# A change to a kernel

A Trainium2 kernel in raw Bass. Each change is traced through the code before it is run; then its result is given, and at the end why.

## The inputs

From the reference program:

~~~python
D_MODEL = 1024
BATCH = 1
SEQ = 128
DEPTH = 1
DEC_BATCH = 1
DEC_SEQ = 512
PAST_LEN = 128
GRID_W = 64
ROPE_BASE = 10000.0
EPS = 1e-6
NEG_INF = -1e30
Q_BLOCK = 128
A_HEADS = 4
A_HEAD_DIM = 64
A_V_DIM = 2 * A_HEAD_DIM
A_WIDTH = A_HEADS * A_V_DIM
B_HEADS = 8
B_KV_HEADS = 2
B_GROUP = B_HEADS // B_KV_HEADS
B_HEAD_DIM = 64
B_WIDTH = B_HEADS * B_HEAD_DIM
WINDOW = 128
QA_COLS = A_HEADS * 2 * A_HEAD_DIM
KA_COLS = A_HEADS * 2 * A_HEAD_DIM
VA_COLS = A_WIDTH
QB_COLS = B_WIDTH
KB_COLS = B_KV_HEADS * B_HEAD_DIM
VB_COLS = B_KV_HEADS * B_HEAD_DIM
GATE_COLS = 2 * D_MODEL
IN_COLS = QA_COLS + KA_COLS + VA_COLS + QB_COLS + KB_COLS + VB_COLS + GATE_COLS
N_GROUPS = 4
EXPERTS_PER_GROUP = 8
N_EXPERTS = N_GROUPS * EXPERTS_PER_GROUP
TOP_K = 2
D_EXPERT = 512
MOE_BLOCK = 128
kernel_name = "hybrid_diffattn_swa_hmoe_dit_step"
_drawn_inputs = setup_inputs
def setup_inputs(seed: int = 0) -> dict:
    key = jax.random.key(seed)
    ks = iter(jax.random.split(key, 40))
    f = jnp.float32
    def nrm(shape, scale=1.0):
        return jax.random.normal(next(ks), shape, f) * scale
    def gain(shape):
        return 1.0 + nrm(shape, 0.05)
    D = D_MODEL
    return {
        'x_prompt': nrm((BATCH, SEQ, D)),
        'x_sample': nrm((DEC_BATCH, DEC_SEQ, D)),
        'c': nrm((DEC_BATCH, D)),
        'cache_diff_k': nrm((DEC_BATCH, DEPTH, PAST_LEN, A_HEADS, 2, A_HEAD_DIM)),
        'cache_diff_v': nrm((DEC_BATCH, DEPTH, PAST_LEN, A_HEADS, A_V_DIM)),
        'cache_swa_k': nrm((DEC_BATCH, DEPTH, PAST_LEN, B_KV_HEADS, B_HEAD_DIM)),
        'cache_swa_v': nrm((DEC_BATCH, DEPTH, PAST_LEN, B_KV_HEADS, B_HEAD_DIM)),
        'c_ctx': nrm((D,)),
        'w_ada': nrm((DEPTH, D, 6 * D), 0.5 * D ** -0.5),
        'b_ada': nrm((DEPTH, 6 * D), 0.01),
        'g_pre_mix': gain((DEPTH, D)),
        'g_post_mix': gain((DEPTH, D)),
        'g_pre_ffn': gain((DEPTH, D)),
        'g_post_ffn': gain((DEPTH, D)),
        'w_in': nrm((DEPTH, D, IN_COLS), D ** -0.5),
        'lam_q1': nrm((DEPTH, A_HEAD_DIM), 0.1),
        'lam_k1': nrm((DEPTH, A_HEAD_DIM), 0.1),
        'lam_q2': nrm((DEPTH, A_HEAD_DIM), 0.1),
        'lam_k2': nrm((DEPTH, A_HEAD_DIM), 0.1),
        'g_diff_head': gain((DEPTH, A_V_DIM)),
        'sink': nrm((DEPTH, B_HEADS), 0.5),
        'w_proj_a': nrm((DEPTH, A_WIDTH, D), A_WIDTH ** -0.5),
        'w_proj_b': nrm((DEPTH, B_WIDTH, D), B_WIDTH ** -0.5),
        'w_out': nrm((DEPTH, D, D), D ** -0.5),
        'w_router_group': nrm((DEPTH, D, N_GROUPS), D ** -0.5),
        'b_router_group': nrm((DEPTH, N_GROUPS), 0.01),
        'w_router_expert': nrm((DEPTH, D, N_EXPERTS), D ** -0.5),
        'b_router_expert': nrm((DEPTH, N_EXPERTS), 0.01),
        'w_e1': nrm((DEPTH, N_EXPERTS, D, D_EXPERT), D ** -0.5),
        'w_e3': nrm((DEPTH, N_EXPERTS, D, D_EXPERT), D ** -0.5),
        'w_e2': nrm((DEPTH, N_EXPERTS, D_EXPERT, D), D_EXPERT ** -0.5),
    }
def setup_inputs(seed=0):
    import zlib
    import numpy as np
    out = dict(_drawn_inputs(seed))
    spreads = {}
    factors = {'g_post_ffn': 3.918, 'lam_k2': 2.694, 'sink': 8.0, 'b_router_expert': 3.017}
    for name, (base, spread) in spreads.items():
        noise = np.random.default_rng([zlib.crc32(name.encode()), seed]).standard_normal(out[name].shape)
        drawn = base * np.exp(spread * noise) if base else spread * noise
        out[name] = __import__('jax').numpy.asarray(drawn.astype(out[name].dtype))
    for name, factor in factors.items():
        out[name] = (out[name] * factor).astype(out[name].dtype)
    return out
~~~

## The kernel

This version passes the check below. Parts that the changes do not touch are left out, as marked.

~~~python
from contextlib import ExitStack
import numpy as np
import concourse.bass as bass
from concourse import mybir
ALU = mybir.AluOpType
ACT = mybir.ActivationFunctionType
F32 = mybir.dt.float32
F32R = mybir.dt.float32r
BF16 = mybir.dt.bfloat16
I32 = mybir.dt.int32
U32 = mybir.dt.uint32
AX = mybir.AxisListType
P = 128
D = 1024
KD = D // P
CTX, LAT, PAST = 128, 512, 128
TOK = CTX + LAT
NT = TOK // P
NLT = LAT // P
AH, HD, AV = 4, 64, 128
# ... lines 21 to 25 left out
ROUNDS = TOK // P
UNIT = 4 * 512
NEG = -1e30
EPS = 1e-6
LAMBDA_INIT = 0.2
# ... lines 31 to 42 stand in the diff
    for i, (kind, _, _) in enumerate(units):
        if kind != "ada":
            split_no[i] = n
            n += 1
    return units, split_no
# ... lines 48 to 59 left out
def build(nc, t):
    units, split_no = schedule()
    NU, NS = len(units), len(split_no)
# ... lines 63 to 67 left out
    with ExitStack() as ctx:
        def sem(name):
            return ctx.enter_context(nc.semaphore(name))
        base = (nc.sbuf_base + 31) // 32 * 32
        place = [base]
        def at(name, cols, dt=F32, offset=None):
            size = cols * (2 if dt == BF16 else 4)
            where = place[0] if offset is None else offset
            if offset is None:
                place[0] += (size + 31) // 32 * 32
                assert place[0] <= nc.sbuf_usable_end, (name, place[0])
            return nc.alloc_sbuf_tensor_at(name, [P, cols], dt, offset=where)
# ... lines 80 to 85 left out
        att_base = place[0]
        qaT = at("qaT", AH * TOK)
        kaT = at("kaT", AH * NKT * P)
        qbT = at("qbT", BG * TOK)
        kbT = at("kbT", NKT * P)
        va = at("va", NKT * 512)
        vb = at("vb", NKT * P)
        att_end = place[0]
        yrow = at("yrow", NT * D, offset=att_base)
# ... lines 95 to 103 stand in the diff
        gprod = at("gprod", FE, offset=att_base + 3 * UNIT * 4 + 2 * D * 4 + FE * 4)
# ... lines 105 to 110 stand in the diff
        maskL = at("maskL", P, BF16)
        maskR = at("maskR", P, BF16)
        ident16 = at("ident16", P, BF16)
# ... lines 114 to 120 stand in the diff
        stat = at("stat", 64)
        half = at("half", 8)
# ... lines 123 to 126 left out
        nsink = at("nsink", BH)
        wr = at("wr", KD * NR)
# ... lines 129 to 135 stand in the diff
        rt = pt[:, 0:1024].rearrange("p (b n) -> p b n", b=2)
        ex = rows[:, 0:2 * 1280].rearrange("p (b n) -> p b n", b=2)
# ... lines 138 to 141 left out
        xrow = rows[:, :].rearrange("p (t n) -> p t n", t=NT)
        yr = yrow[:, :].rearrange("p (t n) -> p t n", t=NT)
        ah = act_hi[:, :].rearrange("p (k n) -> p k n", k=KD)
        al = act_lo[:, :].rearrange("p (k n) -> p k n", k=KD)
        qa_v = qaT[:, :].rearrange("p (h n) -> p h n", h=AH)
        ka_v = kaT[:, :].rearrange("p (h n) -> p h n", h=AH)
# ... lines 148 to 175 left out
        rround = rb("round_k", 2 * NT)
        rrhs = [rb(f"slot_values{k}", NT * ROUNDS * NE) for k in range(2)]
# ... lines 178 to 186 stand in the diff
                return raw_mix[:, slot * UNIT:(slot + 1) * UNIT].rearrange("p (k n) -> p k n", k=4)
            s = slot - RAW_MIX
            return raw_extra[:, s * UNIT:(s + 1) * UNIT].rearrange("p (k n) -> p k n", k=4)
        def whi(slot):
            return hi[:, slot * UNIT:(slot + 1) * UNIT].rearrange("p (k n) -> p k n", k=4)
        def wlo(slot):
            return lo[:, slot * UNIT:(slot + 1) * UNIT].rearrange("p (k n) -> p k n", k=4)
        psum = ctx.enter_context(nc.psum_tensor("psum", [P, 8 * 512], F32))
        def bank(b, n=1):
            return psum[:, b * 512:(b + n) * 512]
# ... lines 197 to 199 left out
        w_ada = t["w_ada"][0].rearrange("(k p) n -> p k n", p=P)
# ... lines 201 to 208 left out
        y_dst = [t["y_prompt"][0]] + [t["y_sample"][0, i * P:(i + 1) * P] for i in range(NLT)]
        new_ka = t["new_diff_k"][0, 0].rearrange("s h m d -> s (h m d)")
# ... lines 211 to 223 stand in the diff
        hi_done = sem("weight_hi_done")
        lo_done = sem("weight_lo_done")
        tile_mm = sem("tile_products_done")
# ... lines 227 to 233 stand in the diff
        xn_done = sem("x_normed")
        xt_done = sem("x_slice_transposed")
        hf_done = sem("h_slice_done")
        hh_done = sem("h_hi_done")
        hl_done = sem("h_lo_done")
        kc_tr = sem("cache_keys_transposed")
        kc_cp = sem("cache_keys_copied")
# ... lines 241 to 268 left out
        g_in = [sem(f"gate_slot{i}_landed") for i in range(2)]
# ... lines 270 to 326 left out
        def groups(i):
            kind, _, _, _, nk, _, _ = steps[i]
# ... lines 329 to 343 left out
        for n, (_, _, _, e) in enumerate(uses):
# ... lines 345 to 350 left out
        def s_view(i):
            kind, _, _, _, nk, _, _ = steps[i]
# ... lines 353 to 362 left out
        before = [sum(1 for n in range(NU) if n % RAW_MIX == s) for s in range(RAW_MIX)] + [0] * (RAW_MOE - RAW_MIX)
# ... lines 364 to 380 left out
        def attention_hi(ac, q):
            ac.wait_ge(pt_dve, emptied[use_no[("o", q, 0)]][1])
            ac.activation(ah[out_place(q)], of.rearrange("p (k n) -> p k n", k=4), ACT.Copy).then_inc(oh_done, 1)
        def attention_lo(ve, q):
# ... lines 385 to 388 left out
            if steps[last_step[q]][0] == "diff":
                ve.tensor_scalar(of, bank(6), gh[:, 0:1], None, ALU.mult).then_inc(pt_dve, 1)
# ... lines 391 to 393 left out
            ve.tensor_tensor(al[out_place(q)], of.rearrange("p (k n) -> p k n", k=4), ah[out_place(q)].bitcast(F32), ALU.subtract).then_inc(ol_done, 1)
        block = ctx.enter_context(nc.Block())
        @block.sync
        def _(sp):
            for i in range(16):
                src = t["c_ctx"] if i < 8 else t["c"][0]
                if i % 8 == 0:
                    sp.dma_start(vecs[i:i + 8, :], src.rearrange("(k p) -> k p", p=P)).then_inc(small_in, 16)
            sp.dma_start(vecs[16:64, :], t["b_ada"][0].rearrange("(k p) -> k p", p=P)).then_inc(small_in, 16)
            for i, name in enumerate(["g_pre_mix", "g_post_mix", "g_pre_ffn", "g_post_ffn"]):
                sp.dma_start(vecs[64 + 8 * i:72 + 8 * i, :], t[name][0].rearrange("(k p) -> k p", p=P)).then_inc(small_in, 16)
# ... lines 405 to 419 stand in the diff
                    sp.wait_ge(lo_done, wait)
                sp.dma_start(raw(slot), src).then_inc(raw_in[slot], 16)
# ... lines 422 to 434 left out
            def a_round(r):
                s0 = NS + 6 * NE * r
                first(r, 0)
                if r == 0:
                    sp.wait_ge(lo_done, NS)
                    sp.wait_ge(h2_out, 16 * NT)
                    sp.wait_ge(h2t_cp, 2 * NT)
                    sp.wait_ge(rl_done, 1)
# ... lines 443 to 453 left out
            sp.wait_ge(tab_done, 1)
# ... lines 455 to 458 left out
            sp.wait_ge(all_scattered, 1)
            for i in range(NT):
                sp.dma_start(raw_pair(i), y_d[2 * P * i:2 * P * (i + 1), :].rearrange("(p k) n -> p (k n)", k=2)).then_inc(yp_in[i], 16)
            for i in range(NT):
                sp.wait_ge(c_out, i + 1)
                sp.dma_start(y_dst[i], xrow[:, i, :]).then_inc(final_out, 16)
            sp.wait_ge(final_out, 16 * NT)
            sp.wait_ge(kv_out, 16 * 4)
        @block.gpsimd
        def _(po):
            chain = [0]
            def link(ins):
# ... lines 471 to 476 stand in the diff
            po.dma_start(sinkb[:, :], t["sink"][0].partition_broadcast(P)).then_inc(cache_in, 16)
# ... lines 478 to 482 left out
            po.dma_start(kcache[:, 0:512], t["cache_diff_k"][0, 0].rearrange("s h m d -> s (h m d)")).then_inc(cache_in, 16)
# ... lines 484 to 492 stand in the diff
            link(po.memset(maskL[:, :], 0.0))
            link(po.memset(maskR[:, :], 0.0))
            link(po.affine_select(out=maskL[:, :], in_=maskL[:, :], compare_op=ALU.is_ge, fill=NEG, base=0,
                                  pattern=[[1, P]], channel_multiplier=-1))
            link(po.affine_select(out=maskR[:, :], in_=maskR[:, :], compare_op=ALU.is_ge, fill=NEG, base=0,
                                  pattern=[[-1, P]], channel_multiplier=1))
            link(po.affine_select(out=upper16[:, :], in_=ones16[:, :], compare_op=ALU.is_gt, fill=0.0, base=0,
                                  pattern=[[1, P]], channel_multiplier=-1))
            link(po.iota(ci_i[:, :], pattern=[[1, P]], base=0, channel_multiplier=0))
            link(po.tensor_copy(cidx[:, :], ci_i[:, :]))
            link(po.tensor_copy(iota32[:, :], ci_i[:, 0:NE]))
            link(po.iota(tv_i[:, :], pattern=[[2 * P, NT], [1, 2]], base=1, channel_multiplier=2))
            po.tensor_copy(tokval[:, :], tv_i[:, :]).then_inc(const_made, 1)
# ... lines 506 to 512 stand in the diff
                if c == 2:
                    po.wait_ge(acc_free, 5 * c + 1)
                    po.dma_start(new_va, va_v[:, 1, :]).then_inc(kv_out, 16)
                elif c in (1, 4):
# ... lines 517 to 551 left out
            for q in range(NOUT):
# ... lines 553 to 557 left out
                po.tensor_tensor(o3, o3, stat[:, 24:28].unsqueeze(2).broadcast_to([P, AH, AV]), ALU.mult).then_inc(o_ready, 1)
# ... lines 559 to 627 left out
            rsqrt(stat[:, 8:8 + NT], stat[:, 0:NT], NT, 1.0 / D).then_inc(c_rs, 1)
        @block.scalar
        def _(ac):
            chain = [0]
            def link(ins):
                chain[0] += 1
                ins.then_inc(ac_link, 1)
                ac.wait_ge(ac_link, chain[0])
            def split_hi(s):
                n = unit_of_split[s]
                _, w = unit_src(n)
# ... lines 639 to 664 stand in the diff
                b = 5 if tr % 2 == 0 else 7
                ac.wait_ge(zt_done, tr + 1)
                key = P * i + (P if i else 0)
                if c == 4:
                    ac.activation(kbT[:, key:key + P], bank(b)[:, 0:P], ACT.Copy).then_inc(zt_cp, 1)
                else:
                    dst = {0: qa_v[:, :, i * P:(i + 1) * P], 1: ka_v[:, :, key:key + P], 3: qb_v[:, :, i * P:(i + 1) * P]}[c]
                    ac.activation(dst, bank(b).rearrange("p (h n) -> p h n", h=4), ACT.Copy).then_inc(zt_cp, 1)
                tr += 1
            for c in range(9):
                split_hi(2 * c + 2)
                for i in range(NT):
                    if c - 1 in (0, 1, 3, 4):
                        copy_transposed(c - 1, i)
                for i in range(NT):
                    ac.wait_ge(tile_mm, 5 * (2 * c + 1) + i + 1)
                    if c in (1, 3, 4, 5):
                        ac.wait_ge(rope_done, NT * {1: 0, 3: 1, 4: 2, 5: 3}[c] + i + 1)
                        if i == 0 and c in (3, 5):
# ... lines 684 to 686 left out
                    if c == 2:
                        ac.activation(va_v[:, 1 + i, :], bank(i), ACT.Copy).then_inc(acc_free, 1)
                    elif c == 4:
                        link(ac.activation(zs[:, i, 0:P], bank(i)[:, 0:P], ACT.Copy))
                        ac.activation(vb_v[:, 1 + i, :], bank(i)[:, P:2 * P], ACT.Copy).then_inc(acc_free, 1)
                    elif c >= 5:
                        ac.activation(zs[:, i, :], bank(i), ACT.Sigmoid).then_inc(acc_free, 1)
                    else:
                        ac.activation(zs[:, i, :], bank(i), ACT.Copy).then_inc(acc_free, 1)
# ... lines 696 to 698 left out
            def exponentials(i):
                kind, b, w = steps[i][0], i % 2, steps[i][4] * P
# ... lines 701 to 709 left out
                for m in range(2):
                    ac.activation(ex[:, b, m * w:(m + 1) * w], s_view(i)[:, m, :], ACT.Exp, bias=soft[:, 16 * b + m:16 * b + m + 1],
                                  scale=SCALE, accum_out=soft[:, 16 * b + 2 + m:16 * b + 3 + m]).then_inc(ex_done, 1)
# ... lines 713 to 716 left out
            for i in range(NSTEP):
                for j, g in enumerate(groups(i)):
# ... lines 719 to 725 left out
                    ac.activation(pt[:, (i % 2) * 1024 + 512:(i % 2) * 1024 + 512 + w], bank(6)[:, 0:w], ACT.Copy).then_inc(pt_act, 1)
# ... lines 727 to 732 left out
            for m in range(12):
                ac.wait_ge(b_tr, m + 1)
                ac.activation(br_v[:, m // 2, (m % 2) * 512:(m % 2) * 512 + 512], bank(5 + m % 2), ACT.Copy).then_inc(b_cp, 1)
# ... lines 736 to 785 left out
            def silu(n, s6):
                ac.wait_ge(moe_mm, s6)
                ac.wait_ge(moe_gp, n)
                ac.activation(gsil[:, :], bank(2), ACT.Silu).then_inc(moe_si, 1)
            def expert(r, e, par, pair, last):
# ... lines 791 to 796 left out
                for j in splits:
                    if (not last and j == 5) or (last and j == 3):
                        ac.wait_ge(moe_gt, n + 1)
                        ac.activation(act_hi[:, 2 * D:2 * D + FE], bank(4), ACT.Copy).then_inc(moe_gh, 1)
# ... lines 801 to 806 left out
            def y_half(n, par, s6, pair, last):
                ac.wait_ge(moe_mm, s6 + (5 if last else 7))
                ac.wait_ge(moe_sc[par], pair * 16)
                ac.activation(ysb[:, par * D:par * D + 512], bank(5), ACT.Copy).then_inc(moe_ya, 1)
# ... lines 811 to 826 left out
            for m in range(4):
# ... lines 828 to 830 left out
                ac.activation(br_v[:, m // 2, (m % 2) * 512:(m % 2) * 512 + 512], bank(m), ACT.Copy).then_inc(g2_cp, 1)
            for i in range(NT):
# ... lines 833 to 835 left out
                ac.activation(pt[:, 1024:2048], raw_pair(i)[:, 0:D], ACT.Square, accum_out=stat[:, i:i + 1]).then_inc(c_sq, 1)
        @block.tensor
        def _(pe):
            def product(out, k_list, w_hi, w_lo, a_hi, a_lo, first, stop):
                for x, (ka_, kw) in enumerate(k_list):
                    s = first and x == 0
                    e = stop and x == len(k_list) - 1
                    pe.matmul(out, a_hi(ka_), w_hi[:, kw, :], start=s, stop=False)
                    pe.matmul(out, a_hi(ka_), w_lo[:, kw, :], start=False, stop=False)
# ... lines 845 to 878 stand in the diff
                if tr < 2:
                    pe.wait_ge(kc_cp, 2)
# ... lines 881 to 884 left out
                for h in range(1 if c == 4 else 4):
                    ins = pe.transpose(bank(b)[:, h * P:(h + 1) * P], zr[:, i, h * P:(h + 1) * P], ident[:, :])
                ins.then_inc(zt_done, 1)
                tr += 1
            for c in range(9):
                w = 256 if c == 4 else 512
# ... lines 891 to 909 stand in the diff
                    if i >= 2:
                        pe.wait_ge(ex_done, EXC[i - 2])
                    elif i == 0:
                        pe.wait_ge(acc_free, 45)
                        pe.wait_ge(zt_cp, NTR)
                q = (qa_v if kind == "diff" else qb_v)[HD * m:HD * m + HD, h, tile * P:(tile + 1) * P]
                base_ = 3 * (i % 2) * 512
                if kind == "diff":
                    k0, n = runs[0]
                    col = base_ + m * (nk * P if nk > 1 else 512)
                    end, pieces = k0 + n * P, []
                    while k0 < end:
                        w = min(end - k0, 512 - col % 512)
                        pieces.append((col, k0, w))
                        col, k0 = col + w, k0 + w
# ... lines 925 to 928 left out
                else:
                    col = base_ + m * 512
# ... lines 931 to 949 left out
            for i in range(NSTEP):
                kind, tile, h, _, nk, vt, q = steps[i]
                b = i % 2
                w = nk * P
                for j, g in enumerate(groups(i)):
# ... lines 955 to 958 left out
                    src = ax[:, b, :] if kind == "diff" else ex[:, b, :]
# ... lines 960 to 988 left out
            for m in range(12):
                if m >= 2:
                    pe.wait_ge(b_cp, m - 1)
                for x in range(4):
                    col = (m // 2) * 8 + (m % 2) * 4 + x
# ... lines 994 to 1123 left out
            for m in range(4):
                for x in range(4):
                    col = 48 + (m // 2) * 8 + (m % 2) * 4 + x
# ... lines 1127 to 1129 left out
        def _(ve):
            chain = [0]
            def link(ins):
                chain[0] += 1
                ins.then_inc(ve_link, 1)
                ve.wait_ge(ve_link, chain[0])
            def split_lo(s):
                n = unit_of_split[s]
                _, w = unit_src(n)
                ve.wait_ge(hi_done, s + 1)
                ve.tensor_tensor(wlo(s % HL)[:, :, 0:w], raw(n % RAW_MIX)[:, :, 0:w], whi(s % HL)[:, :, 0:w].bitcast(F32), ALU.subtract).then_inc(lo_done, 1)
            ve.wait_ge(v_tr, 1)
            ve.tensor_copy(vT[:, 0:97], bank(7)[:, 0:97]).then_inc(v_cp, 1)
            ve.wait_ge(v_cp, 1)
# ... lines 1144 to 1165 stand in the diff
                k = {0: 0, 1: 1, 3: 2, 4: 3}[c]
                ve.wait_ge(acc_free, 5 * c + i + 1)
# ... lines 1168 to 1179 left out
                if c == 3:
                    for n in range(2):
                        link(ve.tensor_tensor(o[:, n], z[:, n], C.unsqueeze(1).broadcast_to([P, 4, HD]), ALU.mult))
                else:
                    link(ve.tensor_tensor(o.rearrange("p (h d) -> p h d", h=nh), z.rearrange("p (h d) -> p h d", h=nh),
                                          C.unsqueeze(1).broadcast_to([P, nh, HD]), ALU.mult))
                ve.wait_ge(rope_b, n_ + 1)
                of_ = zr[:, i, 0:w]
                ve.tensor_tensor(of_, of_, rt[:, n_ % 2, 0:w], ALU.add).then_inc(rope_done, 1)
# ... lines 1189 to 1200 stand in the diff
            link(ve.tensor_tensor(mr[:, 0], mc[:, 16:24, :], g8(72), ALU.mult))
            link(ve.tensor_scalar(mr[:, 1], mc[:, 32:40, :], 1.0, None, ALU.add))
            link(ve.tensor_tensor(mr[:, 1], mr[:, 1], g8(80), ALU.mult))
            link(ve.tensor_copy(mr[:, 2], mc[:, 24:32, :]))
            ve.tensor_tensor(mr[:, 3], mc[:, 40:48, :], g8(88), ALU.mult).then_inc(mod_done, 2)
            ve.wait_ge(cache_in, 16 * 14)
            for x in range(2):
                ve.tensor_tensor_reduce(osq[:, x * HD:(x + 1) * HD], lam[:, 2 * x * HD:(2 * x + 1) * HD], lam[:, (2 * x + 1) * HD:(2 * x + 2) * HD],
                                        1.0, 0.0, ALU.mult, ALU.add, lamv[:, x:x + 1]).then_inc(lam_part, 1)
            ve.wait_ge(lam_part, 2)
            ve.tensor_scalar(nsink[:, :], sinkb[:, :], -1.0, None, ALU.mult).then_inc(lam_sum, 1)
# ... lines 1212 to 1214 left out
            def maximum(i):
                kind, b = steps[i][0], i % 2
# ... lines 1217 to 1219 left out
                if kind == "diff":
                    ve.tensor_scalar(so[:, 0:2], so[:, 8:10], -SCALE, None, ALU.mult).then_inc(mx_done, 1)
                else:
# ... lines 1223 to 1225 left out
                    ve.tensor_tensor(so[:, 10:12], so[:, 0:2], ns, ALU.subtract).then_inc(mx_done, 1)
            def combine(i):
                kind, b, w = steps[i][0], i % 2, steps[i][4] * P
                so = soft[:, 16 * b:16 * b + 16]
                ve.wait_ge(ex_done, EXC[i])
                if kind == "diff":
# ... lines 1232 to 1236 left out
                    ve.scalar_tensor_tensor(ax[:, b, 0:w], ex[:, b, w:2 * w], so[:, 7:8], ax[:, b, 0:w], ALU.mult, ALU.add).then_inc(pa_done, 1)
# ... lines 1238 to 1242 left out
            def output(q):
# ... lines 1244 to 1247 left out
                if steps[i][0] == "diff":
                    ve.tensor_copy(orow[:, :], bank(7)).then_inc(o_cp, 1)
                    ve.wait_ge(o_cp, q + 1)
                    for h in range(AH):
                        a = orow[:, h * AV:(h + 1) * AV]
                        ve.tensor_tensor_reduce(osq[:, h * AV:(h + 1) * AV], a, a, 1.0, 0.0, ALU.mult, ALU.add, stat[:, 16 + h:17 + h]).then_inc(head_sum, 1)
                else:
                    ve.wait_ge(pa_done, i + 1)
                    o3 = orow[:, :].rearrange("p (h d) -> p h d", h=BH)
                    ve.tensor_tensor(o3, bank(7).rearrange("p (h d) -> p h d", h=BH),
                                     rr[:, 8 * (q % 2):8 * (q % 2) + 8].unsqueeze(2).broadcast_to([P, BH, HD]), ALU.mult).then_inc(o_cp, 1)
# ... lines 1259 to 1466 left out
~~~

## The check

Each version is built for the chip and then run in the instruction-level simulator with its race detector on. The run must end, and the outputs must be finite and agree with the reference within bounds. A version can fail by a data race, a semaphore race, a deadlock, NaN or inf, wrong values, a read of memory that it has not written, or a refusal by the build. The simulator fills memory that was never written with NaN and refuses most reads of bytes that still belong to an earlier tile.

## Change 1, to the kernel above

~~~diff
--- before.py
+++ after.py
@@ -31,12 +31,14 @@
 SCALE = HD ** -0.5
 NKT = 6
 RAW_MIX, RAW_MOE, HL = 3, 6, 3
+ADA_FIRST = [0, 2, 1, 3]
 def schedule():
-    units = [("ada", c, u) for c in range(4) for u in range(2)]
-    for c in range(9):
-        units += [("in", c, u) for u in range(2)]
-        if c < 8:
-            units += [("ada", 4 + c, u) for u in range(2)]
+    units = [("in", 0, 0), ("in", 0, 1)]
+    for s in range(1, 18):
+        if s <= 16:
+            units.append(("ada", 4 + (s - 1) // 2, (s - 1) % 2))
+        if s < 17:
+            units.append(("in", (s + 1) // 2, (s + 1) % 2))
     units += [("pa", 0, 0), ("pb", 0, 0), ("pa", 1, 0), ("pb", 1, 0)]
     units += [("out", n, u) for n in range(2) for u in range(2)]
     split_no, n = {}, 0
@@ -95,9 +97,6 @@
         brow = at("brow", 6 * D, offset=att_base + NT * D * 4)
         h2T = at("h2T", D, offset=att_base + (NT + 6) * D * 4)
         assert att_base + (NT + 7) * D * 4 <= att_end
-        scratch = at("scratch", 2 * D, offset=att_base)
-        hf = at("hf", 2 * TOK, offset=att_base + 2 * D * 4)
-        vecs = at("vecs", P, offset=att_base + (2 * D + 2 * TOK) * 4)
         raw_extra = at("raw_extra", (RAW_MOE - RAW_MIX) * UNIT, offset=att_base)
         xg = at("xg", 2 * D, offset=att_base + 3 * UNIT * 4)
         gsil = at("gsil", FE, offset=att_base + 3 * UNIT * 4 + 2 * D * 4)
@@ -105,6 +104,7 @@
         ysb = at("ysb", 2 * D, offset=att_base + 3 * UNIT * 4 + 2 * D * 4 + FE * 8)
         assert 3 * UNIT + 2 * D + 2 * FE + 2 * D <= (NT + 7) * D
         cosin = at("cosin", NLT * 2 * HD)
+        pt_base = place[0]
         pt = at("pt", 2 * 8 * P)
         ident = at("ident", P)
         ones_row = at("ones_row", P)
@@ -114,7 +114,9 @@
         upper16 = at("upper16", P, BF16)
         ones16 = at("ones16", P, BF16)
         vT = at("vT", P)
-        cs = at("cs", 2 * KD)
+        cs = at("silu_c_padded", KD * 32)
+        arow = at("modulation_row_parts", 512)
+        fold = at("fold_parts", 2)
         modc = at("modc", 48 * 2)
         modx = at("modx", 2 * KD * 2)
         modr = at("modr", 4 * 2 * KD)
@@ -129,7 +131,9 @@
         br = at("br", NR)
         cidx = at("cidx", P)
         soft = at("soft", 2 * 16)
+        orow_base = place[0]
         orow = at("orow", 512)
+        osq_base = place[0]
         osq = at("osq", 512)
         zs = rows[:, 0:NT * 512].rearrange("p (t n) -> p t n", t=NT)
         zr = rows[:, NT * 512:].rearrange("p (t n) -> p t n", t=NT)
@@ -178,9 +182,20 @@
         roc = rb("slot_onehot", 2 * P)
         iota32 = at("iota32", NE)
         rr = at("window_norms", 16)
-        ci_i = at("column_index", P, I32, offset=att_base)
-        tv_i = at("token_value", 2 * NT, I32, offset=att_base + P * 4)
-        kcache = at("cached_keys", 640, offset=att_base + (2 * D + 2 * TOK + P) * 4)
+        ci_i = at("column_index", P, I32, offset=osq_base)
+        tv_i = at("token_value", 2 * NT, I32, offset=osq_base + P * 4)
+        kcache = at("cached_keys", 640, offset=att_base + 4 * UNIT * 4)
+        hf = at("hf", 2 * TOK, offset=pt_base)
+        vecs = at("vecs", P, offset=orow_base)
+        hi_base, lo_base, ah_base, al_base = base + RAW_MIX * UNIT * 4, base + (RAW_MIX + HL) * UNIT * 4, base + (RAW_MIX + 2 * HL) * UNIT * 4, base + (RAW_MIX + 2 * HL) * UNIT * 4 + KD * TOK * 4
+        squares_a = at("squares_scratch_a", D, offset=ah_base)
+        squares_v = at("squares_scratch_v", D, offset=al_base)
+        xT = at("x_columns", KD * TOK, offset=al_base)
+        ada_slots = [at(f"ada_first{i}", UNIT, offset=att_base + i * UNIT * 4) for i in range(4)]
+        ada_slots.append(at("ada_first4", UNIT, offset=base + 2 * UNIT * 4))
+        ada_slots.append(at("ada_first5", UNIT, offset=ah_base + 4 * TOK * 4))
+        ada_slots.append(at("ada_first6", UNIT, offset=hi_base + 2 * UNIT * 4))
+        ada_slots.append(at("ada_first7", UNIT, offset=lo_base + 2 * UNIT * 4))
         tokval = at("tokval", 2 * NT)
         def raw(slot):
             if slot < RAW_MIX:
@@ -211,13 +226,28 @@
         new_va = t["new_diff_v"][0, 0].rearrange("s h e -> s (h e)")
         new_kb = t["new_swa_k"][0, 0].rearrange("s h d -> s (h d)")
         new_vb = t["new_swa_v"][0, 0].rearrange("s h d -> s (h d)")
+        def ada_bank(a):
+            return bank(6 + a % 2 if a < 4 else 6)
+        def ada_chunk(a):
+            return ADA_FIRST[a] if a < 4 else a
+        def first_piece(p):
+            return ada_slots[p][:, :].rearrange("p (k n) -> p k n", k=4)
         def unit_src(i):
             kind, c, u = units[i]
             w = 256 if (kind, c) == ("in", 4) else 512
             col = {"in": [QA, KA, VA, QB, KVB] + [GA + 512 * j for j in range(4)]}.get(kind, [512 * j for j in range(12)])[c]
             m = {"ada": w_ada, "in": w_in, "pa": w_pa, "pb": w_pb, "out": w_out}[kind]
             return m[:, 4 * u:4 * u + 4, col:col + w], w
+        def first_src(p):
+            col, u = 512 * ADA_FIRST[p // 2], p % 2
+            return w_ada[:, 4 * u:4 * u + 4, col:col + 512]
         small_in = sem("small_inputs_landed")
+        ada_in = [sem(f"first_ada_piece{i}_landed") for i in range(8)]
+        ident_made = sem("identity_made")
+        sq_v = sem("x_squares_done_by_vector")
+        xn_v = sem("x_normed_by_vector")
+        xt_v = sem("x_slice_copied_by_vector")
+        xt_a = sem("x_slice_copied_by_scalar")
         x_in = [sem(f"x_tile{i}_landed") for i in range(NT)]
         const_made = sem("constants_made")
         raw_in = [sem(f"raw_slot{i}_landed") for i in range(RAW_MOE)]
@@ -227,7 +257,11 @@
         v_tr = sem("vectors_transposed")
         v_cp = sem("vectors_copied")
         cs_done = sem("silu_c_done")
-        ada_mm = sem("ada_chunk_done")
+        ada_mm = sem("ada_piece_done")
+        ada_ev = sem("ada_rows_copied")
+        ada_col = sem("ada_columns_made")
+        mod_part = sem("modulation_part_done")
+        fold_done = sem("fold_made")
         mod_done = sem("modulation_columns_done")
         sq_done = sem("x_squares_done")
         rstd_done = sem("x_rstd_done")
@@ -405,15 +439,22 @@
             sp.dma_start(vecs[96:97, :], t["g_diff_head"]).then_inc(small_in, 16)
             for i in range(NT):
                 sp.dma_start(xrow[:, i, :], x_src[i]).then_inc(x_in[i], 16)
-            for n in range(NU):
-                if n >= RAW_MIX:
-                    kind, c, _ = units[n - RAW_MIX]
+            def load_unit(n):
+                if n == 2:
+                    sp.wait_ge(ada_mm, 5)
+                elif n >= RAW_MIX:
+                    kind, c, u = units[n - RAW_MIX]
                     if kind == "ada":
-                        sp.wait_ge(ada_mm, c + 1)
+                        sp.wait_ge(ada_mm, 2 * c + u + 1)
                     else:
                         sp.wait_ge(lo_done, split_no[n - RAW_MIX] + 1)
                 src, w = unit_src(n)
                 sp.dma_start(raw(n % RAW_MIX)[:, :, 0:w], src).then_inc(raw_in[n % RAW_MIX], 16)
+            load_unit(0)
+            for p in range(4, 8):
+                sp.dma_start(first_piece(p), first_src(p)).then_inc(ada_in[p], 16)
+            for n in range(1, NU):
+                load_unit(n)
             last = [max(n for n in range(NU) if n % RAW_MIX == s) for s in range(RAW_MIX)]
             def load(src, slot, wait):
                 if wait is not None:
@@ -471,6 +512,10 @@
                 chain[0] += 1
                 ins.then_inc(po_link, 1)
                 po.wait_ge(po_link, chain[0])
+            link(po.memset(ident[:, :], 0.0))
+            link(po.affine_select(out=ident[:, :], in_=ident[:, :], compare_op=ALU.not_equal, fill=1.0, base=0,
+                                  pattern=[[-1, P]], channel_multiplier=1))
+            po.memset(cs[:, :], 0.0).then_inc(ident_made, 1)
             lam_names = ["lam_q1", "lam_k1", "lam_q2", "lam_k2"]
             for i, name in enumerate(lam_names):
                 po.dma_start(lam[:, i * HD:(i + 1) * HD], t[name][0].partition_broadcast(P)).then_inc(cache_in, 16)
@@ -484,9 +529,6 @@
             po.dma_start(kcache[:, 512:640], t["cache_swa_k"][0, 0].rearrange("s h d -> s (h d)")).then_inc(cache_in, 16)
             po.dma_start(va_v[:, 0, :], t["cache_diff_v"][0, 0].rearrange("s h e -> s (h e)")).then_inc(cache_in, 16)
             po.dma_start(vb_v[:, 0, :], t["cache_swa_v"][0, 0].rearrange("s h d -> s (h d)")).then_inc(cache_in, 16)
-            link(po.memset(ident[:, :], 0.0))
-            link(po.affine_select(out=ident[:, :], in_=ident[:, :], compare_op=ALU.not_equal, fill=1.0, base=0,
-                                  pattern=[[-1, P]], channel_multiplier=1))
             link(po.tensor_copy(ident16[:, :], ident[:, :]))
             link(po.memset(ones16[:, :], 1.0))
             link(po.memset(half[:, :], -0.5))
@@ -506,7 +548,8 @@
             def rsqrt(out, in_, n, scale):
                 link(po.tensor_scalar(out, in_, scale, EPS, ALU.mult, ALU.add))
                 return po.tensor_tensor(out, out, half[:, 0:n], ALU.pow)
-            po.wait_ge(sq_done, NT)
+            po.wait_ge(sq_done, 3)
+            po.wait_ge(sq_v, 2)
             rsqrt(stat[:, 8:8 + NT], stat[:, 0:NT], NT, 1.0 / D).then_inc(rstd_done, 1)
             rope_no = 0
             for c in range(9):
@@ -639,26 +682,35 @@
                 ac.wait_ge(raw_in[n % RAW_MIX], 16 * (n // RAW_MIX + 1))
                 if s >= HL:
                     ac.wait_ge(tile_mm, 5 * (s - HL + 1))
+                elif s == 2:
+                    ac.wait_ge(ada_mm, 7)
                 ac.activation(whi(s % HL)[:, :, 0:w], raw(n % RAW_MIX)[:, :, 0:w], ACT.Copy).then_inc(hi_done, 1)
+            for p in range(4):
+                ac.dma_start(first_piece(p), first_src(p)).then_inc(ada_in[p], 16)
             ac.wait_ge(v_cp, 1)
-            ac.activation(cs[:, :].rearrange("p (k s) -> p k s", s=2), vT[:, 0:16].rearrange("p (s k) -> p k s", s=2), ACT.Silu).then_inc(cs_done, 1)
-            for i in range(NT):
+            ac.wait_ge(ident_made, 1)
+            ac.activation(cs[:, :].rearrange("p (k s) -> p k s", s=32)[:, :, 0:2], vT[:, 0:16].rearrange("p (s k) -> p k s", s=2), ACT.Silu).then_inc(cs_done, 1)
+            for x, i in enumerate((0, 2, 4)):
                 ac.wait_ge(x_in[i], 16)
-                if i:
-                    ac.wait_ge(sq_done, i)
-                ac.activation(scratch[:, 0:D], xrow[:, i, :], ACT.Square, accum_out=stat[:, i:i + 1]).then_inc(sq_done, 1)
+                if x:
+                    ac.wait_ge(sq_done, x)
+                ac.activation(squares_a[:, :], xrow[:, i, :], ACT.Square, accum_out=stat[:, i:i + 1]).then_inc(sq_done, 1)
             ac.wait_ge(rstd_done, 1)
-            for i in range(NT):
+            for i in (0, 2, 4):
                 ac.activation(xrow[:, i, :], xrow[:, i, :], ACT.Copy, scale=stat[:, 8 + i:9 + i]).then_inc(xn_done, 1)
+            for k in range(1, KD, 2):
+                ac.wait_ge(xt_done, k + 1)
+                ac.activation(xT[:, k * TOK:(k + 1) * TOK], psum[:, 1024:1024 + TOK], ACT.Copy).then_inc(xt_a, 1)
+            ac.wait_ge(kc_tr, 1)
+            ac.wait_ge(ada_mm, 4)
+            ac.activation(ka_v[:, :, P:2 * P], bank(5).rearrange("p (h n) -> p h n", h=4), ACT.Copy).then_inc(kc_cp, 1)
+            ac.activation(kbT[:, P:2 * P], bank(4)[:, 0:P], ACT.Copy).then_inc(kc_cp, 1)
             split_hi(0)
-            split_hi(1)
             for k in range(KD):
                 ac.wait_ge(hf_done, k + 1)
                 ac.activation(ah[:, k, :], hf[:, (k % 2) * TOK:(k % 2 + 1) * TOK], ACT.Copy).then_inc(hh_done, 1)
-            ac.wait_ge(kc_tr, 1)
-            ac.wait_ge(hl_done, KD)
-            ac.activation(ka_v[:, :, P:2 * P], bank(5).rearrange("p (h n) -> p h n", h=4), ACT.Copy).then_inc(kc_cp, 1)
-            ac.activation(kbT[:, P:2 * P], bank(7)[:, 0:P], ACT.Copy).then_inc(kc_cp, 1)
+                if k == 3:
+                    split_hi(1)
             tr = 0
             def copy_transposed(c, i):
                 nonlocal tr
@@ -845,34 +897,51 @@
                     ins = pe.matmul(out, a_lo(ka_), w_hi[:, kw, :], start=False, stop=e)
                 return ins
             pe.wait_ge(small_in, 16 * 8)
-            pe.wait_ge(const_made, 1)
+            pe.wait_ge(ident_made, 1)
             pe.transpose(bank(7)[:, 0:97], vecs[0:97, :], ident[0:97, 0:97]).then_inc(v_tr, 1)
             pe.wait_ge(cs_done, 1)
-            cs3 = cs[:, :].rearrange("p (k s) -> p k s", s=2)
-            def ada(c):
-                n = [x for x, u in enumerate(units) if u[:2] == ("ada", c)]
-                for x in n:
-                    pe.wait_ge(raw_in[x % RAW_MIX], 16 * (x // RAW_MIX + 1))
+            cs3 = cs[:, :].rearrange("p (k s) -> p k s", s=32)
+            def ada_piece(a, u, src):
+                if u == 0 and a >= 2:
+                    pe.wait_ge(mod_part, a - 1 if a < 4 else a)
+                for x in range(4):
+                    q = 32 * x
+                    ins = pe.matmul(ada_bank(a)[q:q + 32, 0:512], cs3[:, 4 * u + x, :], src[:, x, :], start=(u == 0), stop=(u == 1))
+                ins.then_inc(ada_mm, 1)
+            def ada_first(a):
+                for u in range(2):
+                    pe.wait_ge(ada_in[2 * a + u], 16)
+                    ada_piece(a, u, first_piece(2 * a + u))
+            def ada_later(s):
+                n = units.index(("ada", 4 + (s - 1) // 2, (s - 1) % 2))
+                pe.wait_ge(raw_in[n % RAW_MIX], 16 * (n // RAW_MIX + 1))
+                ada_piece(4 + (s - 1) // 2, (s - 1) % 2, raw(n % RAW_MIX))
+            def ada_columns(a):
+                o = ada_bank(a)
+                pe.wait_ge(ada_ev, a + 1)
                 for j in range(4):
-                    for k in range(KD):
-                        col = (4 * c + j) * 2
-                        ins = pe.matmul(bank(6)[:, col:col + 2], raw(n[k // 4] % RAW_MIX)[:, k % 4, j * P:(j + 1) * P], cs3[:, k, :],
-                                        start=(k == 0), stop=(k == KD - 1))
-                ins.then_inc(ada_mm, 1)
-            for c in range(4):
-                ada(c)
-            pe.wait_ge(xn_done, NT)
+                    ins = pe.matmul(o[:, 2 * j:2 * j + 2], arow[0:P, j * P:(j + 1) * P], fold[0:P, :], start=True, stop=True)
+                ins.then_inc(ada_col, 1)
+            pe.wait_ge(fold_done, 1)
+            pe.wait_ge(v_cp, 1)
+            ada_first(0)
+            ada_columns(0)
+            ada_first(1)
+            ada_columns(1)
+            pe.wait_ge(xn_done, 3)
+            pe.wait_ge(xn_v, 2)
             for k in range(KD):
                 if k >= 2:
-                    pe.wait_ge(hf_done, k - 1)
-                for i in range(1, NT):
-                    pe.transpose(bank(k % 2)[:, (i - 1) * P:i * P], xrow[:, i, k * P:(k + 1) * P], ident[:, :])
-                pe.transpose(bank(2 + k % 2)[:, 0:P], xrow[:, 0, k * P:(k + 1) * P], ident[:, :]).then_inc(xt_done, 1)
+                    pe.wait_ge(xt_v if k % 2 == 0 else xt_a, k // 2)
+                b = (k % 2) * 1024
+                for i in range(NT):
+                    ins = pe.transpose(psum[:, b + i * P:b + (i + 1) * P], xrow[:, i, k * P:(k + 1) * P], ident[:, :])
+                ins.then_inc(xt_done, 1)
             pe.wait_ge(cache_in, 16 * 14)
-            pe.wait_ge(v_cp, 1)
+            pe.wait_ge(const_made, 1)
             for h in range(4):
                 pe.transpose(bank(5)[:, h * P:(h + 1) * P], kcache[:, h * P:(h + 1) * P], ident[:, :])
-            pe.transpose(bank(7)[:, 0:P], kcache[:, 512:640], ident[:, :]).then_inc(kc_tr, 1)
+            pe.transpose(bank(4)[:, 0:P], kcache[:, 512:640], ident[:, :]).then_inc(kc_tr, 1)
             tr = 0
             def transpose_rows(c, i):
                 nonlocal tr
@@ -891,19 +960,28 @@
                 for u in range(2):
                     s = 2 * c + u
                     pe.wait_ge(lo_done, s + 1)
+                    if s == 0:
+                        pe.wait_ge(xt_v, KD // 2)
+                        pe.wait_ge(xt_a, KD // 2)
+                        pe.wait_ge(kc_cp, 2)
                     for i in range(NT):
-                        if s == 0 and i == 0:
-                            pe.wait_ge(hl_done, KD)
-                            pe.wait_ge(hf_done, KD)
+                        if s < 2 and i == 0:
+                            pe.wait_ge(hl_done, KD // 2 * (s + 1))
                         if u == 0 and c:
                             pe.wait_ge(acc_free, 5 * (c - 1) + i + 1)
                         sl = slice(i * P, (i + 1) * P)
                         product(bank(i)[:, 0:w], [(4 * u + kk, kk) for kk in range(4)], whi(s % HL)[:, :, 0:w], wlo(s % HL)[:, :, 0:w],
                                 lambda k: ah[:, k, sl], lambda k: al[:, k, sl], u == 0, u == 1).then_inc(tile_mm, 1)
+                        if s == 0 and i < 2:
+                            ada_first(2 + i)
+                        if s == 0 and 1 <= i < 3:
+                            ada_columns(1 + i)
                         if u == 0 and c - 1 in (0, 1, 3, 4):
                             transpose_rows(c - 1, i)
-                if c < 8:
-                    ada(4 + c)
+                        if u == 1 and c and i == 0:
+                            ada_columns(3 + c)
+                        if 1 <= s <= 16 and i == 3:
+                            ada_later(s)
             def scores(i, m):
                 kind, tile, h, runs, nk, _, _ = steps[i]
                 if m == 0:
@@ -1144,22 +1222,74 @@
             ve.tensor_scalar(gh[:, 0:1], vT[:, 96:97], 1.0 - LAMBDA_INIT, None, ALU.mult)
             mc = modc[:, :].rearrange("p (j s) -> p j s", s=2)
             mx4 = modx[:, :].rearrange("p (a k s) -> p a k s", a=2, k=KD)
-            ve.wait_ge(ada_mm, 4)
-            pm = bank(6)[:, 0:96].rearrange("p (j s) -> p j s", s=2)
-            link(ve.tensor_tensor(mc[:, 0:16, :], pm[:, 0:16, :], vT[:, 16:32].unsqueeze(2).broadcast_to([P, 16, 2]), ALU.add))
-            link(ve.tensor_scalar(mx4[:, 0], mc[:, 8:16, :], 1.0, None, ALU.add))
-            link(ve.tensor_tensor(mx4[:, 0], mx4[:, 0], vT[:, 64:72].unsqueeze(2).broadcast_to([P, 8, 2]), ALU.mult))
-            split_lo(0)
-            split_lo(1)
-            for k in range(KD):
-                ve.wait_ge(xt_done, k + 1)
+            ve.wait_ge(ident_made, 1)
+            link(ve.tensor_tensor(fold[:, :], ident[:, 0:2], ident[:, 32:34], ALU.add))
+            link(ve.tensor_tensor(fold[:, :], fold[:, :], ident[:, 64:66], ALU.add))
+            ve.tensor_tensor(fold[:, :], fold[:, :], ident[:, 96:98], ALU.add).then_inc(fold_done, 1)
+            def ada_evacuate(a):
+                ve.wait_ge(ada_mm, 2 * (a + 1))
+                if a:
+                    ve.wait_ge(ada_col, a)
+                ve.tensor_copy(arow[0:P, :], ada_bank(a)[0:P, :]).then_inc(ada_ev, 1)
+            def ada_modulation(a):
+                c = ada_chunk(a)
+                ve.wait_ge(ada_col, a + 1)
+                ve.tensor_tensor(mc[:, 4 * c:4 * c + 4, :], ada_bank(a)[:, 0:8].rearrange("p (j s) -> p j s", s=2),
+                                 vT[:, 16 + 4 * c:20 + 4 * c].unsqueeze(2).broadcast_to([P, 4, 2]), ALU.add).then_inc(mod_part, 1)
+            def input_scale(h):
+                ks = slice(4 * h, 4 * h + 4)
+                ve.wait_ge(mod_part, 2 * h + 2)
+                link(ve.tensor_scalar(mx4[:, 0, ks], mc[:, 8 + 4 * h:12 + 4 * h, :], 1.0, None, ALU.add))
+                link(ve.tensor_tensor(mx4[:, 0, ks], mx4[:, 0, ks], vT[:, 64 + 4 * h:68 + 4 * h].unsqueeze(2).broadcast_to([P, 4, 2]), ALU.mult))
+            def h_slice(k):
                 if k >= 2:
                     ve.wait_ge(hh_done, k - 1)
+                    ve.wait_ge(hl_done, k - 1)
+                if k % 2:
+                    ve.wait_ge(xt_a, k // 2 + 1)
+                else:
+                    ve.wait_ge(xt_v, k // 2 + 1)
                 f = hf[:, (k % 2) * TOK:(k % 2 + 1) * TOK]
-                link(ve.tensor_scalar(f[:, P:TOK], bank(k % 2), mx4[:, 0, k, 1:2], mc[:, k, 1:2], ALU.mult, ALU.add))
-                ve.tensor_scalar(f[:, 0:P], bank(2 + k % 2)[:, 0:P], mx4[:, 0, k, 0:1], mc[:, k, 0:1], ALU.mult, ALU.add).then_inc(hf_done, 1)
+                x = xT[:, k * TOK:(k + 1) * TOK]
+                link(ve.tensor_scalar(f[:, P:TOK], x[:, P:TOK], mx4[:, 0, k, 1:2], mc[:, k, 1:2], ALU.mult, ALU.add))
+                ve.tensor_scalar(f[:, 0:P], x[:, 0:P], mx4[:, 0, k, 0:1], mc[:, k, 0:1], ALU.mult, ALU.add).then_inc(hf_done, 1)
+            def h_low(k):
                 ve.wait_ge(hh_done, k + 1)
-                ve.tensor_tensor(al[:, k, :], f, ah[:, k, :].bitcast(F32), ALU.subtract).then_inc(hl_done, 1)
+                ve.tensor_tensor(al[:, k, :], hf[:, (k % 2) * TOK:(k % 2 + 1) * TOK], ah[:, k, :].bitcast(F32), ALU.subtract).then_inc(hl_done, 1)
+            for x, i in enumerate((1, 3)):
+                ve.wait_ge(x_in[i], 16)
+                if x:
+                    ve.wait_ge(sq_v, x)
+                ve.tensor_tensor_reduce(squares_v[:, :], xrow[:, i, :], xrow[:, i, :], 1.0, 0.0, ALU.mult, ALU.add, stat[:, i:i + 1]).then_inc(sq_v, 1)
+            ada_evacuate(0)
+            ada_modulation(0)
+            ve.wait_ge(rstd_done, 1)
+            for i in (1, 3):
+                ve.tensor_scalar(xrow[:, i, :], xrow[:, i, :], stat[:, 8 + i:9 + i], None, ALU.mult).then_inc(xn_v, 1)
+            ada_evacuate(1)
+            ada_modulation(1)
+            for k in range(0, KD, 2):
+                ve.wait_ge(xt_done, k + 1)
+                ve.tensor_copy(xT[:, k * TOK:(k + 1) * TOK], psum[:, 0:TOK]).then_inc(xt_v, 1)
+            input_scale(0)
+            for k in range(4):
+                h_slice(k)
+                if k:
+                    h_low(k - 1)
+            h_low(3)
+            split_lo(0)
+            ada_evacuate(2)
+            ada_modulation(2)
+            ada_evacuate(3)
+            ada_modulation(3)
+            input_scale(1)
+            for k in range(4, KD):
+                h_slice(k)
+                if k > 4:
+                    h_low(k - 1)
+            h_low(KD - 1)
+            split_lo(1)
+            ve.wait_ge(const_made, 1)
             rope_no = [0]
             def rope(c, i):
                 n_ = rope_no[0]
@@ -1189,12 +1319,14 @@
                 rope_no[0] += 1
             for c in range(9):
                 split_lo(2 * c + 2)
+                if c:
+                    ada_evacuate(3 + c)
+                    ada_modulation(3 + c)
                 if c in (0, 1, 3, 4):
                     for i in range(NT):
                         rope(c, i)
                 split_lo(2 * c + 3)
-            ve.wait_ge(ada_mm, 12)
-            link(ve.tensor_tensor(mc[:, 16:48, :], pm[:, 16:48, :], vT[:, 32:64].unsqueeze(2).broadcast_to([P, 32, 2]), ALU.add))
+            ve.wait_ge(mod_part, 12)
             mr = modr[:, :].rearrange("p (a s k) -> p a k s", a=4, s=2)
             def g8(c0):
                 return vT[:, c0:c0 + 8].unsqueeze(2).broadcast_to([P, 8, 2])
~~~

### Trace

1. Hunks in order.
- `schedule()`: the weight stream now starts with `in(0,0)`, `in(0,1)`, then alternates one `ada` piece with one `in` piece; `NU` drops from 50 to 42.
- SBUF placement: `scratch` goes; `hf`, `vecs`, `kcache`, `ci_i`, `tv_i` move; `cs` is padded to 32 columns per k; `arow`, `fold`, `squares_a`, `squares_v`, `xT` and eight `ada_slots` are added.
- Helpers and semaphores: `ada_bank`, `first_src`, `ada_in`, `ada_ev`, `ada_col`, `mod_part`, `xt_v`, `xt_a`; `ada_mm` now counts pieces.
- SP: `load_unit`, waiting on `ada_mm >= 2*c+u+1`; pieces 4 to 7 are loaded directly.
- Pool: `ident` and the zeroed `cs` come first; the rsqrt waits on both square counters.
- ScalarE: pieces 0 to 3 loaded, squares shared, odd `xT` copies, cache keys copied earlier, `split_hi(1)` inside the slice loop.
- PE: column-tiled ada products, fold products, x transposes in PSUM columns 0 to 639 and 1024 to 1663, ada pieces between token tiles.
- VectorE: evacuation, modulation, `h_slice`, `h_low`, and one ada evacuation per c.

2. Do the overlays collide? The attention region in floats: `qaT` 0 to 2560, `kaT` to 5632, `qbT` to 8192, `kbT` to 8960, `va` to 12032, `vb` to 12800. Slots 0 to 3 fill 0 to 8192; `kcache` fills 8192 to 8832, inside `kbT`. The first write over slots 0 to 3 is the `kaT` copy, behind `ac.wait_ge(ada_mm, 4)`; the write into `kbT` follows `kc_tr`. Both close.

3. The other early pieces. Piece 4 is raw slot 2, and `load_unit(2)` waits `ada_mm >= 5`. Piece 5 covers `ah` slices 4 to 7; `ah[4]` needs `hf_done >= 5`, which VectorE gives after `ada_evacuate(2)` waited for `ada_mm >= 6`. Piece 6 is hi slot 2, guarded by `ada_mm >= 7`. Piece 7 is lo slot 2, and `split_lo(2)` comes after `ada_evacuate(3)` waited for 8. All four close.

4. `xT` and `al` share bytes. `h_low(k)` writes `al[k]` after `hh_done >= k+1`, which follows `hf_done`, so `xT[k]` has been read. `squares_v` ends before `xT` is written: `sq_v >= 2`, `rstd_done`, `xn_v`, `xt_done`. Closed.

5. Ada arithmetic. `start=(u == 0)` opens a group at partitions 32x. The Trainium skill's PSUM page says the bits are cleared per bank and written quadrant, so four quadrant groups in one bank are independent. Quadrant x holds k = x and 4+x. `fold` has a 1 where p % 32 equals s, so the fold product adds the four quadrants. Padded rows are zero from `po.memset(cs...)`, ordered by `ident_made`. Bank reuse: a=2 waits `mod_part >= 1`, a=3 waits 2, a=4 waits 4, a=5 waits 5. Column starts 0/32/64/96 are legal. Values and order close.

6. The opening handshake. `h_slice(2)` needs `hh_done >= 1` and `hl_done >= 1`; `h_low(0)` is issued before it. The s=0 products need `hl_done >= 4` and `lo_done >= 1`, both given before VectorE blocks on `ada_mm >= 6`. PE runs `ada_first(2)` after tile 0, `ada_first(3)` and `ada_columns(2)` after tile 1, `ada_columns(3)` after tile 2; VectorE answers with `ada_ev` 3 and 4. No cycle up to s=1.

7. The unit table: n=0 split 0, n=1 split 1, n=2 ada(4,0), n=3 split 2, n=4 ada(4,1), n=5 split 3, n=6 ada(5,0), n=7 split 4, n=8 ada(5,1), n=9 split 5. Slot is n % 3.
- n=3 waits `lo_done >= 1`; n=4 waits `lo_done >= 2`.
- n=5 waits for n=2: `ada_mm >= 9`, given by `ada_later(1)` at s=1, i=3.
- n=6 waits `lo_done >= 3`.
- n=7 waits for n=4: `2*4+1+1 = 10`. The first eight pieces make 8, `ada_later(1)` makes 9, `ada_later(2)` makes 10. So split 4 cannot be loaded until `ada_later(2)`.

8. Where is `ada_later(2)` in PE order? At s=2 (c=1, u=0) each i runs the product, then `transpose_rows(0, i)`, and only then `if 1 <= s <= 16 and i == 3: ada_later(s)`. So transposes tr = 0, 1, 2, 3 all precede it.

9. Do these transposes need ScalarE? Their banks are 5 and 7 by tr parity, as in `b = 5 if tr % 2 == 0 else 7`. Only the first two are covered by `if tr < 2: pe.wait_ge(kc_cp, 2)`. tr=2 rewrites bank 5, which ScalarE empties with `zt_cp`. The lines with the wait for tr >= 2 are left out, but reuse of bank 5 after the copy of tr=0 requires `zt_cp >= 1`, and tr=3 requires 2. No other engine is shown emptying those transposes.

10. Where is the ScalarE copy of tr=0? In the loop at c=1: `split_hi(2 * c + 2)` is `split_hi(4)`, and `copy_transposed(0, i)` follows it. `split_hi(4)` has n=7 and waits `raw_in[1] >= 16*(7//3+1) = 48`, that is units 1, 4 and 7 landed. Its other wait, `tile_mm >= 10`, is met at the end of s=1. ScalarE therefore blocks on unit 7 before any `zt_cp`.

11. Closing the circle: ScalarE waits for unit 7; SP waits at `load_unit(7)` for `ada_mm >= 10`; PE reaches the tenth piece only after transposes tr=2 and 3; these wait for `zt_cp`, which ScalarE gives only after `split_hi(4)`. Could another copy of unit 7's data or another `ada_mm` increment break it? Slot 1 gets no other mix load, and `ada_mm` rises only in `ada_piece`. Nothing does.

12. Was this absent before? Split 4 was then unit 16, behind unit 13, split 3, so it waited `lo_done >= 4`. Units 14 and 15 ahead of it waited `ada_mm >= 5`, given at the end of c=0, and `lo_done >= 3`. None depended on s=2 transposes. The change creates the dependence by putting ada(4,1) three units ahead of split 4 and consuming it at i=3.

13. Ranking. Overlays, bank reuse and arithmetic close. The cycle at s=2 does not depend on timing, since every member is an in-order queue blocked by a count. The forecast is a stop with PE at the third transposed tile of c=0, ScalarE in `split_hi(4)` and SP in `load_unit(7)`. The residual doubt is the omitted PE wait for tr >= 2, though without it bank 5 would be overwritten unread.

Verdict before the run: it deadlocks (chance of passing: 5 in 100).

### Result

The version deadlocked.

~~~text
DeadlockException: Deadlock detected!
simulate(): machine quiescent with 6 timeline(s) still parked — deadlock:
  Core 0: ACT waits for SP, SP waits for PE, PE waits for ACT.
  The program has branches, so an instruction said to be still to come may never run.
  Core 0: ACT is stuck at I-1517 (EventSemaphore, just before kernel.py:687): raw_slot1_landed (Sem121) is 32 and must be >= 48. SP I-171 (DMACopy, kernel.py:452) would add 16, but SP is stuck at it; 26 more instructions would add to it.
  Core 0: SP is stuck at I-171 (DMACopy, kernel.py:452): ada_piece_done (Sem132) is 9 and must be >= 10. PE I-3483 (Matmult, kernel.py:909) would add 1, but comes 25 instructions after I-3455, where PE is stuck; 14 more instructions would add to it.
  Core 0: PE is stuck at I-3455 (EventSemaphore, just before kernel.py:955): transposed_projection_copied (Sem153) is 0 and must be >= 1. ACT I-1520 (Activation, kernel.py:724) would add 1, but comes 2 instructions after I-1517, where ACT is stuck; 19 more instructions would add to it.
  Core 0: DVE is stuck at I-8933 (TensorTensor, kernel.py:1218): weight_hi_done (Sem126) is 4 and must be >= 5. ACT I-1518 (Activation, kernel.py:687) would add 1, but comes 1 instruction after I-1517, where ACT is stuck; 141 more instructions would add to it.
  Core 0: PL is stuck at I-751 (DMACopy, kernel.py:562): accumulator_evacuated (Sem148) is 5 and must be >= 6. ACT I-1531 (Activation, kernel.py:747) would add 1, but comes 8 instructions after I-1517, where ACT is stuck; 39 more instructions would add to it.
~~~

## Trying a fix

Step 11 found this cycle: ACT needs `raw_slot1_landed` 48, SP `ada_piece_done` 10, PE `transposed_projection_copied` 1. The repair must issue each even `ada_later(s)` before that stage's transposes; its weights need nothing from them. The same order recurs at s = 4, 8 and 10.

~~~diff
--- before.py
+++ after.py
@@ -977,10 +977,10 @@
                         if s == 0 and 1 <= i < 3:
                             ada_columns(1 + i)
+                        if 1 <= s <= 16 and i == (3 if u else 0):
+                            ada_later(s)
                         if u == 0 and c - 1 in (0, 1, 3, 4):
                             transpose_rows(c - 1, i)
                         if u == 1 and c and i == 0:
                             ada_columns(3 + c)
-                        if 1 <= s <= 16 and i == 3:
-                            ada_later(s)
             def scores(i, m):
                 kind, tile, h, runs, nk, _, _ = steps[i]
~~~

At even s, unit 2s waits only for `lo_done >= s`, already met when PE enters the stage. `ada_later(s)` then frees the slot for split s + 2 before PE needs a new `zt_cp`. Odd pieces stay at i = 3, after `ada_columns`. Piece order, counts and space stay the same, and bank 6 is apart from banks 5 and 7. The risk is a fault beyond s = 2, or in left-out lines, that the deadlock hid. Chance of passing: 84 in 100.

The patched version passed the check.

The run confirms that the circle is gone and that no second fault shows in the check; the patched version was not run on a chip. "must issue each even `ada_later(s)` before that stage's transposes" is too strong: at s = 2 the first two could stay ahead of it, and only those from the third on had to follow it. The order recurs at s = 4, 8 and 10 in the printed code; that it closes the same circle there rests on left-out waits. The patch gives up queueing even pieces behind three more tiles' products. Copying before `split_hi` should also mend it.

## Why change 1 failed

The rule comes from the code: a load whose slot is freed by a product on PE is safe only if that product does not queue behind work that needs ScalarE to get past its wait for the same load.

Before the change the slots ahead of split 4 were freed by work that did not need the s=2 transposes, so the same ScalarE order was harmless.

A chip would hang too: the waits are unsatisfiable, which the Trainium skill's page on debugging hangs names as a usual cause.

The trace in hindsight. Steps 7 to 11 decided it; their counts and the order around the third transpose hold.

- Step 1, "one ada evacuation per c": `if c:` skips c=0, so the loop makes 8 over nine values of c.
- Step 11, "Slot 1 gets no other mix load": units 10, 13 and so on to 40 also use slot 1. They queue behind unit 7 on SP, so the circle stands.

Step 9 rested on left-out PE lines, and the message settled that doubt. The trace named no second fault, and the run of the patched version showed none.

To carry over. When a change reorders the loads through a ring of slots, follow each slot's reuse wait to the product that frees it. Check that this product does not stand, on its own queue, behind work whose buffer is released only after the engine waiting for that load moves on.
